# A change to a kernel

A Trainium2 kernel in Tile. Each change is traced through the code before it is run; then its result is given, and at the end why.

## The inputs

From the reference program:

~~~python
D_MODEL = 1024
BATCH = 1
SEQ = 1024
DEPTH = 2
N_MIXERS = 2
N_DIFF = (DEPTH + 1) // 2
N_GLA = DEPTH // 2
DIFF_HEADS = 8
DIFF_HEAD_DIM = 64
DIFF_V_DIM = 2 * DIFF_HEAD_DIM
DIFF_WIDTH = DIFF_HEADS * 2 * DIFF_HEAD_DIM
ROPE_THETA = 10000.0
Q_BLOCK = 128
LAMBDA_INIT_STD = 0.1
GLA_HEADS = 4
GLA_KEY_DIM = D_MODEL // 2
GLA_VAL_DIM = D_MODEL
GLA_DK = GLA_KEY_DIM // GLA_HEADS
GLA_DV = GLA_VAL_DIM // GLA_HEADS
GLA_GATE_RANK = 16
GLA_GATE_TEMP = 16.0
GLA_CHUNK = 64
D_FF = 2816
CONV_WIDTH = 3
NORM_EPS = 1e-6
kernel_name = 'hybrid_diffattn_gla_convffn'
_drawn_inputs = setup_inputs
def setup_inputs(seed: int = 0) -> dict:
    key = jax.random.key(seed)
    ks = jax.random.split(key, 20)
    f32 = jnp.float32
    def w(k, shape, fan_in):
        return jax.random.normal(k, shape, f32) * (fan_in ** -0.5)
    def gain(k, shape):
        return 1.0 + 0.01 * jax.random.normal(k, shape, f32)
    return {
        'x': jax.random.normal(ks[0], (BATCH, SEQ, D_MODEL), f32),
        'norm_mix': gain(ks[1], (DEPTH, D_MODEL)),
        'norm_ffn': gain(ks[2], (DEPTH, D_MODEL)),
        'norm_final': gain(ks[3], (D_MODEL,)),
        'diff_w_qkv': w(ks[4], (N_DIFF, D_MODEL, 3 * DIFF_WIDTH), D_MODEL),
        'diff_w_o': w(ks[5], (N_DIFF, DIFF_WIDTH, D_MODEL), DIFF_WIDTH),
        'diff_lambda': LAMBDA_INIT_STD * jax.random.normal(ks[6], (N_DIFF, 4, DIFF_HEAD_DIM), f32),
        'diff_subln': gain(ks[7], (N_DIFF, DIFF_V_DIM)),
        'gla_w_in': w(ks[8], (N_GLA, D_MODEL, 2 * GLA_KEY_DIM + 2 * GLA_VAL_DIM), D_MODEL),
        'gla_w_a1': w(ks[9], (N_GLA, D_MODEL, GLA_GATE_RANK), D_MODEL),
        'gla_w_a2': w(ks[10], (N_GLA, GLA_GATE_RANK, GLA_KEY_DIM), GLA_GATE_RANK),
        'gla_b_a': 0.1 * jax.random.normal(ks[11], (N_GLA, GLA_KEY_DIM), f32),
        'gla_norm': gain(ks[12], (N_GLA, GLA_DV)),
        'gla_w_o': w(ks[13], (N_GLA, GLA_VAL_DIM, D_MODEL), GLA_VAL_DIM),
        'ffn_w_up': w(ks[14], (DEPTH, D_MODEL, 2 * D_FF), D_MODEL),
        'ffn_conv_w': w(ks[15], (DEPTH, CONV_WIDTH, 2 * D_FF), CONV_WIDTH),
        'ffn_conv_b': 0.01 * jax.random.normal(ks[16], (DEPTH, 2 * D_FF), f32),
        'ffn_w_down': w(ks[17], (DEPTH, D_FF, D_MODEL), D_FF),
    }
def setup_inputs(seed=0):
    import zlib
    import numpy as np
    out = dict(_drawn_inputs(seed))
    spreads = {}
    factors = {'norm_mix': 3.114,
     'norm_ffn': 5.679,
     'norm_final': 35.906,
     'diff_subln': 5.497,
     'gla_norm': 64.0,
     'ffn_conv_b': 5.743,
     'gla_b_a': 2.875}
    for name, (base, spread) in spreads.items():
        noise = np.random.default_rng([zlib.crc32(name.encode()), seed]).standard_normal(out[name].shape)
        drawn = base * np.exp(spread * noise) if base else spread * noise
        out[name] = __import__('jax').numpy.asarray(drawn.astype(out[name].dtype))
    for name, factor in factors.items():
        out[name] = (out[name] * factor).astype(out[name].dtype)
    return out
~~~

## The kernel

This version passes the check below. Parts that the changes do not touch are left out, as marked.

~~~python
# ... lines 1 to 5 stand in the diff
from concourse import mybir
from concourse._compat import with_exitstack
F32 = mybir.dt.float32
F32R = mybir.dt.float32r
I32 = mybir.dt.int32
AF = mybir.ActivationFunctionType
ALU = mybir.AluOpType
PSUM = bass.MemoryType.PSUM
DRAM = bass.MemoryType.DRAM
P = 128
D = 1024
T = 1024
NT = T // P
KT = D // P
EPS = 1e-6
HEADS = 8
# ... lines 22 to 24 left out
GH = 4
# ... lines 26 to 30 left out
FF = 2816
NF = FF // P
# ... lines 33 to 36 left out
def trunk(ctx, tc, x, norm_mix, norm_ffn, norm_final, wqk, wv, w_o, lam_in, subln,
# ... lines 38 to 40 left out
    const = ctx.enter_context(tc.tile_pool(name="const", bufs=1))
    wpool = ctx.enter_context(tc.tile_pool(name="wpool", bufs=2))
    small = ctx.enter_context(tc.tile_pool(name="small", bufs=4))
    slots = ctx.enter_context(tc.tile_pool(name="slots", bufs=1))
    psb = ctx.enter_context(tc.tile_pool(name="psb", bufs=2, space=PSUM))
    psm = ctx.enter_context(tc.tile_pool(name="psm", bufs=4, space=PSUM))
    dram = ctx.enter_context(tc.tile_pool(name="dram", bufs=1, space=DRAM))
# ... lines 48 to 54 left out
    XH = const.tile([P, KT, T], F32R, name="XH")
    XL = const.tile([P, KT, T], F32R, name="XL")
    o_scr = dram.tile([2 * HEADS, P, T], F32, name="o_scr")
    h_scr = dram.tile([NT, P, D], F32, name="h_scr")
    r_scr = dram.tile([2, NT, P, D], F32, name="r_scr")
    g_scr = dram.tile([2, NF, P, T], F32, name="g_scr")
    def f32(ap):
        return ap.bitcast(F32)
    def slot(i, name, dt=F32, shape=None):
        return slots.tile(shape or [P, 1024], dt, name=name, tag=f"s{i}")
    class Ring:
        def __init__(self, ids, dt=F32):
            self.ids, self.n, self.dt = ids, 0, dt
        def __call__(self, name, shape=None, dt=None):
            i = self.ids[self.n % len(self.ids)]
            self.n += 1
            return slot(i, name, dt or self.dt, shape)
    def mm_ps(name):
        return psm.tile([P, 512], F32, name=name, tag="mm")
    def big_ps(name):
        return psb.tile([P, 1024], F32, name=name, tag="big")
    last_load = []
    def staged(src):
        st = wpool.tile([P, 1024], F32, name="st", tag="st", bufs=3)
        last_load.append(nc.sync.dma_start(st, src))
        return st
    order, loaded = [], []
    def prefetch(eng_lo=None):
        while len(loaded) < 2 and order and order[0] is not None:
            s = order.pop(0)
            loaded.append((s, split_w(s, eng_lo)))
    def load_w(src, eng_lo=None):
        prefetch(eng_lo)
        s, w = loaded.pop(0)
        assert str(s) == str(src), (s, src)
        return w
    def split_w(src, eng_lo=None):
        st = staged(src)
        hi, lo = (wpool.tile([P, 1024], F32R, name="w" + z, tag="w" + z, bufs=2) for z in "hl")
# ... lines 94 to 109 stand in the diff
            mm3(ps, wh[:, k, :], wl[:, k, :], XH[:, k, half(hf)], XL[:, k, half(hf)],
                k == 0, k == KT - 1)
    def project_tok(ps, w2, t):
        for k in range(KT):
            wh, wl = (z.rearrange("p (k c) -> p k c", k=4) for z in w2[k // 4])
            tok = slice(t * P, (t + 1) * P)
            mm3(ps, XH[:, k, tok], XL[:, k, tok], wh[:, k % 4, :], wl[:, k % 4, :],
                k == 0, k == KT - 1)
    def half(hf):
        return slice(512 * hf, 512 * hf + 512)
    def load_gain(src):
        return staged(src.broadcast_to([P, D]))
    def norm_scale(src, hn, gain):
        ss = small.tile([P, 1], F32, name="ss")
        nc.scalar.activation(hn, src, AF.Square, accum_out=ss)
        ms = small.tile([P, 1], F32, name="ms")
        nc.vector.tensor_scalar(ms, ss, 1.0 / D, EPS, op0=ALU.mult, op1=ALU.add)
        rs = small.tile([P, 1], F32, name="rs")
        nc.gpsimd.tensor_tensor(rs, ms, mhalf, op=ALU.pow)
        nc.vector.scalar_tensor_tensor(hn, src, rs, gain, op0=ALU.mult, op1=ALU.mult)
        return hn
    def norm_halves(src, hn, gain):
        ss = small.tile([P, 2], F32, name="ss2")
        for dh in range(2):
            nc.scalar.activation(hn[:, half(dh)], src[:, half(dh)], AF.Square, scale=D ** -0.5,
                                 accum_out=ss[:, dh:dh + 1])
        ms = small.tile([P, 1], F32, name="ms")
        nc.vector.scalar_tensor_tensor(ms, ss[:, 0:1], EPS, ss[:, 1:2], op0=ALU.add, op1=ALU.add)
        rs = small.tile([P, 1], F32, name="rs")
        nc.gpsimd.tensor_tensor(rs, ms, mhalf, op=ALU.pow)
        for dh in range(2):
            nc.vector.scalar_tensor_tensor(hn[:, half(dh)], src[:, half(dh)], rs, gain[:, half(dh)],
                                           op0=ALU.mult, op1=ALU.mult)
        return hn
    def norm_to_X(hn, t):
        for g in range(2):
            pt = mm_ps("pt")
            for j in range(4):
                k = 4 * g + j
                nc.tensor.transpose(pt[:, j * P:(j + 1) * P], hn[:, k * P:(k + 1) * P], ident)
            pv = pt.rearrange("p (a b) -> p a b", a=4)
            dst = (slice(None), slice(4 * g, 4 * g + 4), slice(t * P, (t + 1) * P))
            nc.scalar.copy(XH[dst], pv)
            nc.vector.tensor_tensor(XL[dst], pv, f32(XH[dst]), op=ALU.subtract)
    class Blocks:
        def __init__(self, layer):
            self.tmp = TMP[layer]
            self.s = {n: [[slot(S_SLOTS[layer][n][2 * z + i], f"{n}{z}{i}", F32R, [P, 2, 512]) for i in range(2)]
                          for z in range(2)] for n in ("S2", "S3", "S4")}
        def parts(self, n):
            if n in self.s:
                return [[(2 * i, z) for i, z in enumerate(p)] for p in self.s[n]]
            d, tok = {"A11": (0, 0), "A12": (4, 0), "A22": (4, 1), "S1": (0, 1)}[n]
            return [[(0, X[:, d:d + 4, half(tok)])] for X in (XH, XL)]
        def operand(self, n, z, k):
            views = self.parts(n)[z]
            first, v = views[k // 2 if len(views) == 2 else 0]
            return v[:, k - first, :]
        def put(self, n, src, t):
            pt = mm_ps("pt")
            for k in range(4):
                nc.tensor.transpose(pt[:, k * P:(k + 1) * P], src[:, k * P:(k + 1) * P], ident)
            pv = pt.rearrange("p (a b) -> p a b", a=4)
            tok = slice(t * P, (t + 1) * P)
            for (k, hi), (_, lo) in zip(*self.parts(n)):
# ... lines 175 to 196 stand in the diff
            norm_to_X(*waiting.pop(0))
    def split_rows(src, i):
        hl = slot(i, "hl", F32R, [P, 2, 512])
        nc.vector.tensor_copy(hl[:, 0, :], src)
        nc.vector.tensor_tensor(hl[:, 1, :], src, f32(hl[:, 0, :]), op=ALU.subtract)
        return hl
    def rstd_rows(hl, y, tmp, n):
        ss = mm_ps("ssp")
        nc.tensor.matmul(ss, lhsT=ones, rhs=hl[:, 0, :], start=True, stop=False)
        nc.tensor.matmul(ss, lhsT=ones, rhs=hl[:, 1, :], start=False, stop=True)
        nc.vector.tensor_scalar(tmp, ss, 1.0 / n, EPS, op0=ALU.mult, op1=ALU.add)
        nc.scalar.activation(y, tmp, AF.Ln)
        nc.scalar.activation(y, y, AF.Exp, scale=-0.5)
# ... lines 210 to 232 stand in the diff
               {"S2": (14, 15, 16, 17), "S3": (6, 7, 2, 21), "S4": (12, 13, 27, 11)})
    UP_W = ((0, 20, 10, 12, 13, 26, 6), (0, 4, 26, 10, 24, 25, 22))
    UP_T = (7, 23)
    UP_C = ((8, 9, 7), (8, 9, 23))
    UP_U = ((4, 3, 5), (19, 3, 20))
    UP_R = ((1, 21), (1, 5))
    UP_R2 = ((2,), (18,))
    RES2 = ((14, 15, 16, 17, 18, 19, 22, 11), (14, 15, 16, 17, 6, 7, 2, 12))
    DOWN = (((0, 20, 10, 12), (13, 26, 6, 25), (24, 23, 27, 2), (1, 21, 8, 9)),
            ((0, 4, 26, 10), (24, 25, 22, 21), (13, 27, 11, 18), (1, 5, 8, 9)))
    class OutProjection:
        def __init__(self, layer, w_out, base, res_src):
            self.layer = layer
# ... lines 246 to 251 stand in the diff
                self.g[k] = slot(ih, "gh", F32R), slot(il, "gl", F32R)
# ... lines 253 to 301 stand in the diff
        def start(self):
            self.fetch(0)
            r1 = self.raw[0][0]
            self.block(0, "B11", r1[:, half(0)])
            self.block(0, "B21", r1[:, half(1)])
        def fetch(self, f):
            raw = self.raw[f] = [wpool.tile([P, 1024], F32, name="st", tag="st", bufs=3) for _ in range(3 if f else 2)]
            nc.sync.dma_start(raw[0], wup[self.layer, f])
            nc.sync.dma_start(raw[1], wup[self.layer, NF + f])
        def block(self, f, n, src):
            i, places = self.n % 11, UP_W[self.layer]
            self.n += 1
            tag = "w" + "hl"[(i - 7) % 2]
            w = (slot(places[i], f"uw{i}", F32R) if i < 7 else
                 wpool.tile([P, 1024], F32R, name=tag, tag=tag, bufs=2))
            nc.scalar.copy(w[:, half(0)], src)
            nc.gpsimd.tensor_tensor(w[:, half(1)], src, f32(w[:, half(0)]), op=ALU.subtract)
            self.w[f, n] = w
        def sums(self, f):
            if not f:
                self.raw[0].append(slot(UP_T[self.layer], "ut"))
            r1, r2, t = self.raw[f]
            one, two, sub = half(0), half(1), ALU.subtract
            nc.vector.tensor_tensor(t[:, one], r2[:, two], r1[:, one], op=sub)
            nc.vector.tensor_tensor(t[:, two], r2[:, one], t[:, one], op=sub)
            nc.vector.tensor_tensor(r2[:, two], r2[:, one], r2[:, two], op=sub)
            if f:
                self.block(f, "B11", r1[:, one])
                self.block(f, "B21", r1[:, two])
            self.block(f, "T2", t[:, two])
            nc.vector.tensor_tensor(t[:, two], r1[:, two], t[:, two], op=sub)
            self.block(f, "T3", r2[:, two])
        def others(self, f):
            _, r2, t = self.raw.pop(f)
# ... lines 336 to 355 stand in the diff
            product(x, f, "A11", "B11", True)
            nc.scalar.copy(rv[:, one], x)
            if f:
                third(f - 1)
            product(y, f, "A12", "B21", True)
            nc.vector.tensor_tensor(cg[:, one], y, rv[:, one], op=ALU.add)
            U[f] = x, rv, cg, cu
        def middle(f):
            x, rv, cg, cu = U[f]
            z = big_ps("ps_z")[:, one]
            U[f] += z,
            r2 = r2_ring("r2")[:, one]
            product(x, f, "S2", "T2", False)
            nc.scalar.copy(rv[:, two], x)
            product(z, f, "S3", "T3", True)
            product(x, f, "S1", "T1", False)
            nc.scalar.copy(r2, x)
            nc.vector.tensor_tensor(cu[:, two], z, r2, op=ALU.add)
        def third(f):
            x, _, _, cu, _ = U[f]
            product(x, f, "S4", "B22", False)
            nc.scalar.copy(cu[:, one], x)
        def end(f):
            _, rv, cg, cu, z = U.pop(f)
            product(z, f, "A22", "T4", False)
            nc.vector.tensor_tensor(cg[:, two], z, rv[:, two], op=ALU.add)
            b, a = u_ring("b"), u_ring("a")
            for u, c, n in ((b, cu, NF + f), (a, cg, f)):
                nc.scalar.activation(u, c, AF.Identity, bias=cv[:, n, 3:4], scale=cv[:, n, 2:3])
                nc.vector.scalar_tensor_tensor(u[:, 1:], c[:, :T - 1], cv[:, n, 1:2], u[:, 1:],
                                               op0=ALU.mult, op1=ALU.add)
                nc.vector.scalar_tensor_tensor(u[:, 2:], c[:, :T - 2], cv[:, n, 0:1], u[:, 2:],
                                               op0=ALU.mult, op1=ALU.add)
            nc.scalar.activation(a, a, AF.Silu)
            nc.vector.tensor_tensor(a, a, b, op=ALU.mult)
            nc.sync.dma_start(g_scr[layer, f], a)
        up.sums(0)
        up.others(0)
        up.fetch(1)
        for f in range(NF):
# ... lines 396 to 401 stand in the diff
            if f + 1 < NF:
                up.others(f + 1)
            if f + 2 < NF:
                up.fetch(f + 2)
        third(NF - 1)
        end(NF - 1)
        if order:
            order.pop(0)
        res, pairs = [], {}
# ... lines 411 to 427 stand in the diff
                    down(f)
            for t in range(NT):
                accumulate_tile(res, t, [pairs[f] for f in fs])
        for f in range(NF - 3, NF):
            if f not in pairs:
                down(f)
        gain = load_gain(gain_src)
        prefetch()
        hn_ring = Ring(HN[layer])
        for t in range(NT):
            accumulate_tile(res, t, [pairs[f] for f in range(NF - 3, NF)])
            flush(1)
            last = layer == 1 and t == NT - 1
            after(t, (norm_halves if last else norm_scale)(res[t], hn_ring("hn"), gain), res)
    temps = Ring([8, 10])
    def rope_stack_units(h, st, parts=False):
        roped, vt = [temps("qr"), temps("kr")], temps("vt")
        sh = slot(12, "sh")
        QL = slot(9 + 2 * (h % 2), "ql", F32R)
        QH = [slot(4 * (h % 2) + m, f"qh{m}", F32R) for m in range(2)]
        KS = [slot(4 * (h % 2) + 2 + m, f"ks{m}", F32R) for m in range(2)]
        vh, vl = (slot(18 + i, "v" + "hl"[i], F32R) for i in range(2))
        st[h] = QH, QL, KS, vh, vl
        W = {}
        lo, up = slice(0, 64), slice(64, 128)
        def rope(s, hf):
            ps = mm_ps("psq")
# ... lines 455 to 458 left out
            nc.vector.tensor_tensor(r, ps, st["cos"][:, cols], op=ALU.mult)
            nc.gpsimd.tensor_tensor(sh[:, cols], sh[:, cols], st["sin"][:, cols], op=ALU.mult)
            nc.gpsimd.tensor_tensor(r, r, sh[:, cols], op=ALU.add)
        def dma(dst, src):
            nc.sync.dma_start(f32(dst), f32(src))
        def stack_q():
            nc.scalar.copy(QH[0], roped[0])
            nc.gpsimd.tensor_tensor(QL, roped[0], f32(QH[0]), op=ALU.subtract)
            dma(QH[1][up], QH[0][up])
            dma(QH[1][lo], QH[0][up])
            dma(QH[0][up], QH[0][lo])
        def stack_k():
            kl = slot(12, "kl", F32R)
            nc.scalar.copy(KS[0], roped[1])
            nc.gpsimd.tensor_tensor(kl, roped[1], f32(KS[0]), op=ALU.subtract)
            dma(KS[1][up], KS[0][up])
            dma(KS[1][lo], kl[up])
            dma(KS[0][up], kl[lo])
        def value(hf):
            ps = mm_ps("psv")
            project_T(ps, W[2], hf)
            nc.scalar.copy(vt[:, half(hf)], ps)
        def value_T():
            for g in range(2):
                ps = mm_ps("psw")
# ... lines 484 to 486 left out
                nc.vector.tensor_tensor(vl[:, half(g)], ps, f32(vh[:, half(g)]), op=ALU.subtract)
        def load(s):
            W[s] = load_w((wqk[2 * h], wqk[2 * h + 1], wv[h])[s], nc.vector if h == 0 else None)
# ... lines 490 to 496 left out
        for name, i, src in (("cos", 20, cos_t), ("sin", 21, sin_t), ("mask", 22, causal)):
# ... lines 498 to 514 left out
    def attention(st, proj, value_T):
# ... lines 516 to 519 left out
        def scores(h, i):
            w = (i + 1) * P
            QH, QL, KS, _, _ = st[h]
            qt = slice(i * P, (i + 1) * P)
            rc = small.tile([P, 2], F32, name="rc")
            sums = small.tile([P, 2], F32, name="sums")
            places = (p_place(h, i),) if w <= 512 else (p_place(h, i), 25)
# ... lines 527 to 541 left out
            for m in range(2):
# ... lines 543 to 547 left out
                nc.scalar.activation(pm[:, :w], pm[:, :w], AF.Exp, bias=nmax, scale=-1.0,
                                     accum_out=sums[:, m:m + 1])
# ... lines 550 to 557 left out
        def transposes(h, i, a):
# ... lines 559 to 561 left out
            for j0 in range(0, i + 1, 4):
# ... lines 563 to 567 left out
                ah, al = (z[:, :n, b * P:(b + 1) * P] for z in aT[h, g][j0 // 4])
# ... lines 569 to 571 left out
        def values(h, g):
# ... lines 573 to 575 left out
            vh, vl = st[h][3:]
            nj = 2 * g + 2
            for j in range(nj):
                ah, al = aT[h, g][j // 4]
                q0 = P if j == nj - 1 else 0
                js = slice(j * P, (j + 1) * P)
                mm3(o[:, q0:], vh[:, js], vl[:, js], ah[:, j % 4, q0:], al[:, j % 4, q0:],
# ... lines 583 to 585 left out
        def finish(h, hf):
            o = oT[h]
            a = slot(13, "sq", F32, [P, 2, 512])
            nc.scalar.activation(a[:, 0, :], o, AF.Square)
            on = slot(27, "on")[:, :512]
            nc.scalar.mul(on, o, st["sub"])
            hl = split_rows(a[:, 0, :], 26)
            def rest():
                y = a[:, 1, :]
                rstd_rows(hl, y, a[:, 0, :], P)
                nc.vector.tensor_tensor(y, on, y, op=ALU.mult)
                if h == HEADS - 1:
                    proj.put(h, half(hf), y)
                else:
                    nc.sync.dma_start(o_scr[h, :, half(hf)], y)
            later.append(rest)
        pend, later = [], []
        def drain():
            while pend:
                h, i, a = pend.pop(0)
# ... lines 606 to 608 left out
        for h in range(HEADS):
            units = rope_stack_units(h + 1, st) if h + 1 < HEADS else proj.first_units()
            next_v = units.pop() if h + 1 < HEADS else None
            for i in range(NT):
                a = scores(h, i)
                for _ in range((UNITS, UNITS_FIRST, UNITS_LAST)[0 if 0 < h < HEADS - 1 else 1 if h == 0 else 2][i]):
                    if units:
                        units.pop(0)()
                while later:
                    later.pop(0)()
                drain()
                if i == 0 and value_T is not None:
                    value_T()
                pend.append((h, i, a))
            for u in units:
                u()
                while later:
# ... lines 626 to 633 stand in the diff
        st0 = wpool.tile([P, 1024], F32, name="st", tag="st", bufs=3).bitcast(I32)
        mv = st0[:, :len(LEVELS) * P].rearrange("p (a b) -> p a b", a=len(LEVELS))
        nc.sync.dma_start(mv, lvl_mask)
        nc.gpsimd.tensor_copy(masks, mv)
        gn = const.tile([P, 2], F32, name="gn")
        nc.sync.dma_start(gn, gnorm)
        ba = const.tile([P, GH], F32, name="ba")
        nc.sync.dma_start(ba, gba)
        a2s = wpool.tile([P, 1024], F32, name="st", tag="st", bufs=3)[:, :GH * DK]
        for i in range(P // 16):
            nc.sync.dma_start(a2s[16 * i:16 * i + 16], ga2)
        a2 = slot(25, "a2", F32R)[:, :GH * DK]
        nc.vector.tensor_copy(a2, a2s)
        nc.vector.tensor_tensor(a2[64:128], a2s[64:128], f32(a2[64:128]), op=ALU.subtract)
        z1 = slot(22, "z1", F32R)
        q, k, b, vs, sr, fac = {}, {}, {}, {}, {}, {}
        d_ring = Ring([8, 9, 10, 11])
        def gates():
            st = wpool.tile([P, 1024], F32, name="st", tag="st", bufs=3)
            a1f = st[:, :KT * 16].rearrange("p (k c) -> p k c", k=KT)
            nc.sync.dma_start(a1f, ga1)
            a1 = wpool.tile([P, 1024], F32R, name="wh", tag="wh", bufs=2).rearrange("p (k c) -> p k c", k=KT)
            av = a1.rearrange("p k (n z c) -> p k n z c", n=4, z=2)
            for n in range(4):
                nc.vector.tensor_copy(av[:, :, n, 0], a1f)
                nc.vector.tensor_tensor(av[:, :, n, 1], a1f, f32(av[:, :, n, 0]), op=ALU.subtract)
            for hf in range(2):
                ps = mm_ps("psz")
                for kk in range(KT):
                    nc.tensor.matmul(ps, lhsT=a1[:, kk, :], rhs=XH[:, kk, half(hf)], start=kk == 0, stop=False)
                    nc.tensor.matmul(ps, lhsT=a1[:, kk, :], rhs=XL[:, kk, half(hf)], start=False, stop=kk == KT - 1)
                z = z1[:, half(hf)]
                nc.scalar.copy(z, ps)
                for n in (32, 96):
                    nc.vector.tensor_tensor(z[n:n + 32], ps[n:n + 32], f32(z[n:n + 32]), op=ALU.subtract)
        def qk_units(hd):
            q[hd], k[hd] = slot(2 * (hd % 2), "q"), slot(2 * (hd % 2) + 1, "k")
            W = {}
            def unit(s, hf):
                if hf == 0:
                    W[s] = load_w(gqk[2 * hd + s])
                ps = mm_ps("psq")
                project_T(ps, W[s], hf)
                if s == 0:
                    nc.scalar.mul(q[hd][:, half(hf)], ps, DK ** -0.5)
                else:
                    nc.scalar.copy(k[hd][:, half(hf)], ps)
                flush()
            return [lambda s=s, hf=hf: unit(s, hf) for s in range(2) for hf in range(2)]
        def r_units(hd):
            sr[hd] = [slot(6 + e, "r") for e in range(2)]
            W = {}
            def unit(e, hf):
                if hf == 0:
                    W[e] = load_w(gr[2 * hd + e])
                ps = mm_ps("psr")
                project_T(ps, W[e], hf)
                last = nc.scalar.activation(sr[hd][e][:, half(hf)], ps, AF.Silu)
                if e == 1 and hf == 1:
                    with tc.issue_after(getattr(last, "ins", last)):
                        nc.scalar.preload_act_table_set("natural_log_exp_and_others")
            return [lambda e=e, hf=hf: unit(e, hf) for e in range(2) for hf in range(2)]
        def v_units(hd):
            vs[hd] = [[slot(14 + 2 * i + hf, "v" + "hl"[i], F32R, [P, 4, DV]) for hf in range(2)] for i in range(2)]
            W = []
            def unit(t):
                if t == 0:
                    W.extend(load_w(gv[2 * hd + i]) for i in range(2))
                ps = mm_ps("psv")
                project_tok(ps[:, :DV], W, t)
                vh, vl = (z[t // 4][:, t % 4, :] for z in vs[hd])
                nc.scalar.copy(vh, ps[:, :DV])
                nc.vector.tensor_tensor(vl, ps[:, :DV], f32(vh), op=ALU.subtract)
            return [lambda t=t: unit(t) for t in range(NT)]
        def decay(hd):
            b[hd] = slot(4 + hd % 2, "b")
            bb, e = b[hd], slot(12, "e")
# ... lines 711 to 723 left out
        def level_units(hd):
            acc = slot(24, "acc")
            av = acc.rearrange("p (c i) -> p c i", c=NCH)
            qq, kk, bb = q[hd], k[hd], b[hd]
# ... lines 728 to 738 left out
            def prepare(m):
                d = d_ring("d")
                def blocks(z):
                    return z.rearrange("p (n w) -> p n w", w=2 * m)
                bv, dv = blocks(bb), blocks(d)
                mid = bv[:, :, m - 1:m].broadcast_to([P, T // (2 * m), m])
                nc.vector.tensor_tensor(dv[:, :, :m], mid, bv[:, :, :m], op=ALU.subtract)
                nc.vector.tensor_tensor(dv[:, :, m:], bv[:, :, m:], mid, op=ALU.subtract)
                nc.scalar.activation(d, d, AF.Exp, scale=1.0 / 16)
                nc.gpsimd.tensor_tensor(dv[:, :, :m], dv[:, :, :m], blocks(kk)[:, :, :m], op=ALU.mult)
                nc.vector.tensor_tensor(dv[:, :, m:], dv[:, :, m:], blocks(qq)[:, :, m:], op=ALU.mult)
                return d
            def put(n, d):
                ps = big_ps("psl")
                pv, dv = (z.rearrange("p (c i) -> p c i", c=NCH) for z in (ps, d))
                ks, qs = slice(0, P - LEVELS[n]), slice(LEVELS[n], P)
                if n > 2:
                    ks = qs = slice(0, P)
                for c in range(NCH):
                    nc.tensor.matmul(pv[ks, c, qs], lhsT=dv[:, c, ks], rhs=dv[:, c, qs], start=True, stop=True)
                if n == 0:
                    nc.vector.tensor_copy(av[ks, :, qs], pv[ks, :, qs])
                else:
                    nc.vector.copy_predicated(av[ks, :, qs], masks[ks, n:n + 1, qs].broadcast_to([ks.stop, NCH, P - qs.start]),
                                              pv[ks, :, qs])
# ... lines 764 to 776 left out
        def inside(hd, av):
            EH, EL = (slot(18 + i, "e" + "hl"[i], F32R, [P, 4, 2, P]) for i in range(2))
# ... lines 779 to 784 left out
        def cross(hd, A):
            EH, EL, _ = A
# ... lines 787 to 820 left out
        def outputs(hd, hf, A, S):
            EH, EL, O = A
# ... lines 823 to 855 left out
        def run(units, n=1):
            for _ in range(n):
                if units:
                    units.pop(0)()
# ... lines 860 to 866 left out
        for hd in range(GH):
            vu = nxt
            av, diagonal, prepare, put = level_units(hd)
            diagonal()
            ds = []
            for n, m in enumerate(LEVELS):
                ds.append(prepare(m))
                if n >= 1:
                    put(n - 1, ds[n - 1])
                run(vu)
            put(len(LEVELS) - 1, ds[-1])
            run(vu, NT)
            last = hd == GH - 1
            nxt = r_units(hd) + (proj.first_units() if last else qk_units(hd + 1))
            across(hd)
            A = inside(hd, av)
# ... lines 883 to 886 left out
            S = slot(21, "S", F32, [P, 3, DV])
# ... lines 888 to 891 left out
            if not last:
                decay(hd + 1)
            run(nxt, 2)
            rest = finish(hd, 0, outputs(hd, 0, A, S))
            run(nxt, 2)
            rest()
            rest = finish(hd, 1, outputs(hd, 1, A, S))
            run(nxt, 1)
            if not last:
                nxt = v_units(hd + 1)
                run(nxt, 2)
            else:
                run(nxt, 3)
            rest()
            if last:
                run(nxt, NT)
# ... lines 908 to 914 stand in the diff
                order += [gv[2 * hd], gv[2 * hd + 1]]
                order += [gr[2 * hd], gr[2 * hd + 1]]
                order += [gqk[2 * hd + 2], gqk[2 * hd + 3]] if hd + 1 < GH else []
    st = {}
    x_ring, h_ring = Ring([14, 15, 16, 17, 0, 1, 2, 3]), Ring([4, 5, 6, 7])
    xts = []
    for t in range(NT):
        xts.append(x_ring("xt"))
        nc.sync.dma_start(xts[t], x[t * P:(t + 1) * P, :])
        if t == 0:
            nc.sync.dma_start(ident, ident_in)
            gain = load_gain(norm_mix[0:1, :])
        if t == 3:
            prefetch(nc.vector)
    attention_consts(st)
    load, rope, stack_q, stack_k, value, value_T = rope_stack_units(0, st, True)
    for t in range(NT):
        norm_to_X(norm_scale(xts[t], h_ring("hn0"), gain), t)
        if t == 3:
            load(0)
            rope(0, 0)
        if t == 5:
            load(1)
            rope(1, 0)
    rope(0, 1)
    rope(1, 1)
    stack_q()
    load(2)
    value(0)
    stack_k()
    value(1)
# ... lines 946 to 964 stand in the diff
    quad, r = pos // 32, pos % 32
    freq = 16 * quad + r % 16
    inv = (1.0 / (ROPE_THETA ** (np.arange(0, 64, 2, dtype=np.float64) / 64))).astype(f4)
    ang = (np.arange(T, dtype=f4)[None, :] * inv[freq][:, None]).astype(np.float64)
    sign = np.where(r < 16, -1.0, 1.0)[:, None]
    cos = np.tile(np.cos(ang), (2, 1)).astype(f4)
    sin = np.tile(np.sin(ang) * sign, (2, 1)).astype(f4)
# ... lines 972 to 975 left out
    for n, m in enumerate(LEVELS):
        masks[:, n, :] = (j // (2 * m) == i // (2 * m)) & (j % (2 * m) < m) & (i % (2 * m) >= m)
    return cos, sin, causal, masks, np.eye(P, dtype=f4)
# ... lines 979 to 981 left out
def _units(w):
    s = _stationary(w)
    s[NF:] = np.concatenate([s[NF:, :, 512:], s[NF:, :, :512]], axis=2)
# ... lines 985 to 993 left out
def _layout(a):
    order = _rope_order()
    wq = a["diff_w_qkv"][0]
    qk = _stationary(wq[:, :2048]).reshape(2, HEADS, P, KT, P)[..., order]
# ... lines 998 to 1002 left out
    cw = cw.reshape(2, 4, 2 * NF, P).transpose(0, 3, 2, 1)
    cos, sin, causal, masks, eye = _constants()
    return {
        "x": a["x"][0], "norm_mix": a["norm_mix"], "norm_ffn": a["norm_ffn"],
        "norm_final": a["norm_final"][None, :],
# ... lines 1008 to 1020 left out
def kernel(**inputs):
# ... lines 1022 to 1025 left out
    for name, a in _layout({k: np.asarray(v) for k, v in inputs.items()}).items():
        a = np.ascontiguousarray(a)
        arrays[f"in_{name}_dram"] = a
        args.append(nc.dram_tensor(f"in_{name}_dram", a.shape, mybir.dt.from_np(a.dtype), kind="ExternalInput").ap())
    args.append(nc.dram_tensor("out_0_dram", (T, D), F32, kind="ExternalOutput").ap())
# ... lines 1031 to 1034 left out
~~~

## The check

Each version is built for the chip and then run in the instruction-level simulator with its race detector on. The run must end, and the outputs must be finite and agree with the reference within bounds. A version can fail by a data race, a semaphore race, a deadlock, NaN or inf, wrong values, a read of memory that it has not written, or a refusal by the build. The simulator fills memory that was never written with NaN and refuses most reads of bytes that still belong to an earlier tile. Tile gives a tile its slot at its first write; tiles of one tag take their slots in the order in which the code first writes them, while other ready work may be reordered; a deadlock over slots is found when the kernel is built. The race detector takes semaphore waits and drains, with what follows from them, as order. Queue order serves between TensorE's matmuls and transposes, except in the row-tile case below; on another engine it does not order a compute instruction's write after an earlier compute instruction's read, whatever the distance. It also counts as data races, when nothing orders them, two engines on one PSUM bank and 32-partition quadrant, reads included; two matmuls from different row tiles of one tiling mode into one bank and quadrant; and two Pool instructions in which different Q7 cores both read or both write the same 16 partitions, the cores being counted from each operand's start partition. A wait on an engine's compute instruction covers its earlier compute instructions. Most reads of SBUF or PSUM bytes last written under another tensor's name are refused, padding included.

## Change 1, to the kernel above

~~~diff
--- before.py
+++ after.py
@@ -1,5 +1,5 @@
 import math
-from contextlib import ExitStack, nullcontext
+from contextlib import ExitStack, contextmanager, nullcontext
 import numpy as np
 import concourse.bass as bass
 import concourse.tile as tile
@@ -94,16 +94,21 @@
         nc.scalar.copy(hi, st)
         (eng_lo or nc.gpsimd).tensor_tensor(lo, st, f32(hi), op=ALU.subtract)
         return hi, lo
-    def load_split(src, ih, il, name, eng_lo=None):
-        st = staged(src)
+    def split(st, ih, il, name, eng_lo=None):
         h, lo = slot(ih, name + "h", F32R), slot(il, name + "l", F32R)
         nc.scalar.copy(h, st)
         (eng_lo or nc.gpsimd).tensor_tensor(lo, st, f32(h), op=ALU.subtract)
         return h, lo
+    queue = []
+    @contextmanager
+    def in_order(new=False):
+        with tc.issue_after(queue[-1]) if queue and not new else nullcontext():
+            yield
+        queue[:] = [next(i for i in reversed(nc.cur_bb.bb.instructions) if i.engine == mybir.EngineType.PE)]
     def mm3(ps, ah, al, bh, bl, first, last, **kw):
         nc.tensor.matmul(ps, lhsT=ah, rhs=bh, start=first, stop=False, **kw)
         nc.tensor.matmul(ps, lhsT=ah, rhs=bl, start=False, stop=False, **kw)
-        return nc.tensor.matmul(ps, lhsT=al, rhs=bh, start=False, stop=last, **kw)
+        nc.tensor.matmul(ps, lhsT=al, rhs=bh, start=False, stop=last, **kw)
     def project_T(ps, w, hf):
         wh, wl = (z.rearrange("p (k c) -> p k c", k=KT) for z in w)
         for k in range(KT):
@@ -175,22 +180,22 @@
                 ks = pv[:, k:k + hi.shape[1], :]
                 nc.scalar.copy(hi[:, :, tok], ks)
                 nc.vector.tensor_tensor(lo[:, :, tok], ks, f32(hi[:, :, tok]), op=ALU.subtract)
-        def add(self, h0, h1, t):
+        def first_row(self, h0, t):
+            for i, n in enumerate(("A11", "A12")):
+                self.put(n, h0[:, half(i)], t)
+        def sums(self, h0, h1, t):
             a11, a12, a21, a22 = h0[:, half(0)], h0[:, half(1)], h1[:, half(0)], h1[:, half(1)]
             tmp = slot(self.tmp, "tmp")
             s3, s2 = tmp[:, half(0)], tmp[:, half(1)]
             eng = nc.vector if t == 3 else nc.gpsimd
-            self.put("A11", a11, t)
             nc.gpsimd.tensor_tensor(s3, a11, a21, op=ALU.subtract)
-            self.put("A12", a12, t)
             eng.tensor_tensor(a21, a21, a22, op=ALU.add)
             eng.tensor_tensor(s2, a21, a11, op=ALU.subtract)
-            self.put("A22", a22, t)
             nc.gpsimd.tensor_tensor(a11, a12, s2, op=ALU.subtract)
-            self.put("S2", s2, t)
-            self.put("S3", s3, t)
-            self.put("S1", a21, t)
-            self.put("S4", a11, t)
+            return (("A22", a22), ("S2", s2), ("S3", s3), ("S1", a21), ("S4", a11))
+        def others(self, blocks, t):
+            for n, src in blocks:
+                self.put(n, src, t)
     waiting = []
     def flush(lag=0):
         while len(waiting) > lag:
@@ -210,23 +215,28 @@
         nc.vector.scalar_tensor_tensor(tmp, tmp, -0.5, y, op0=ALU.mult, op1=ALU.mult)
         nc.vector.tensor_tensor(tmp, tmp, y, op=ALU.mult)
         nc.vector.scalar_tensor_tensor(y, tmp, 1.5, y, op0=ALU.add, op1=ALU.mult)
-    def accumulate_tile(res, t, pairs, res_src=None):
-        old = res[t]
-        if old is None:
-            old = res[t] = slot(RES[1][t], f"res{t}")
-            nc.sync.dma_start(old, res_src(t))
+    def accumulate_tiles(res, ts, pairs):
+        ps = [mm_ps("pacc") for _ in range(2 * len(ts))]
+        for n, ((gh, gl), (wh, wl)) in enumerate(pairs):
+            for i, p in enumerate(ps):
+                tok, dh = slice(ts[i // 2] * P, (ts[i // 2] + 1) * P), i % 2
+                mm3(p, gh[:, tok], gl[:, tok], wh[:, half(dh)], wl[:, half(dh)],
+                    n == 0, n == len(pairs) - 1)
+        for i, p in enumerate(ps):
+            r, dh = res[ts[i // 2]], i % 2
+            nc.vector.tensor_tensor(r[:, half(dh)], p, r[:, half(dh)], op=ALU.add)
+    def accumulate_tile(res, t, pairs):
         for dh in range(2):
             ps = mm_ps("pacc")
             for n, ((gh, gl), (wh, wl)) in enumerate(pairs):
                 tok = slice(t * P, (t + 1) * P)
                 mm3(ps, gh[:, tok], gl[:, tok], wh[:, half(dh)], wl[:, half(dh)],
                     n == 0, n == len(pairs) - 1)
-            nc.vector.tensor_tensor(res[t][:, half(dh)], ps, old[:, half(dh)], op=ALU.add)
+            nc.vector.tensor_tensor(res[t][:, half(dh)], ps, res[t][:, half(dh)], op=ALU.add)
     RES = ((0, 1, 2, 3, 20, 21, 4, 5), (0, 1, 18, 3, 4, 5, 19, 20))
-    G_SLOTS = ({0: (8, 9), 1: (10, 12), 2: (22, 25), 3: (11, 24), 4: (23, 27), 5: (10, 12), 6: (13, 26), 7: (6, 7)},
-               {0: (8, 9), 1: (26, 10), 2: (2, 21), 3: (12, 13), 4: (27, 11), 5: (26, 10), 6: (24, 25), 7: (22, 23)})
-    W_SLOTS = ({2: (14, 15), 3: (16, 17), 4: (18, 19), 5: (8, 9)},
-               {2: (14, 15), 3: (16, 17), 4: (6, 7), 5: (8, 9)})
+    G_SLOTS = ({0: (8, 9), 1: (10, 12), 2: (11, 22), 3: (23, 24), 4: (25, 14), 5: (10, 12), 6: (13, 26), 7: (6, 7)},
+               {0: (8, 9), 1: (26, 10), 2: (2, 21), 3: (27, 12), 4: (11, 13), 5: (26, 10), 6: (24, 25), 7: (22, 23)})
+    W_SLOTS = ({4: (15, 16), 5: (8, 9)}, {2: (14, 15), 3: (16, 17), 5: (8, 9)})
     HN = ((2, 4, 3), (18, 19, 3))
     TMP = (5, 20)
     S_SLOTS = ({"S2": (14, 15, 16, 17), "S3": (18, 19, 22, 25), "S4": (11, 24, 23, 27)},
@@ -246,6 +256,7 @@
             self.slots, self.w_slots = G_SLOTS[layer], W_SLOTS[layer]
             self.w_out, self.base, self.res_src = w_out, base, res_src
             self.res, self.g, self.pairs = [None] * NT, {}, {}
+            self.raw, self.late = {}, []
         def put(self, k, cols, y):
             if k not in self.g:
                 ih, il = self.slots[k]
@@ -253,49 +264,88 @@
             gh, gl = self.g[k]
             nc.scalar.copy(gh[:, cols], y)
             nc.vector.tensor_tensor(gl[:, cols], y, f32(gh[:, cols]), op=ALU.subtract)
+        def stage(self, k):
+            if k not in self.g and k not in self.raw:
+                self.raw[k] = [staged(o_scr[self.base + k])] + ([staged(self.w_out[k])] if k in self.w_slots else [])
         def prepare(self, ks):
             for k in ks:
-                g = self.g.get(k) or load_split(o_scr[self.base + k], *self.slots[k], "g", nc.vector)
-                w = load_split(self.w_out[k], *self.w_slots[k], "w", nc.vector if k % 2 else None) if k in self.w_slots else load_w(self.w_out[k])
+                self.stage(k)
+                g = self.g.get(k)
+                if g is None:
+                    g = split(self.raw[k].pop(0), *self.slots[k], "g", None if k == 2 else nc.vector)
+                if k in self.w_slots:
+                    w = split(self.raw[k].pop(0) if k in self.raw else staged(self.w_out[k]), *self.w_slots[k], "w")
+                else:
+                    w = load_w(self.w_out[k])
                 self.pairs[k] = g, w
         def first_units(self):
+            early = range(6) if self.base == 0 else (0, 1, 4, 5, 3)
+            late = (6, 7) if self.base == 0 else (2, 6, 7)
+            def load(t):
+                self.res[t] = slot(RES[self.layer][t], f"res{t}")
+                nc.sync.dma_start(self.res[t], self.res_src(t))
             def begin():
                 with tc.issue_after(last_load[-1].ins):
-                    for t in range(NT) if self.base == 0 else (0, 1, 3, 4, 5):
-                        self.res[t] = slot(RES[self.layer][t], f"res{t}")
-                        nc.sync.dma_start(self.res[t], self.res_src(t))
+                    for t in early:
+                        load(t)
                 self.prepare((0, 1))
-            return ([begin]
-                    + [lambda t=t: accumulate_tile(self.res, t, [self.pairs[0], self.pairs[1]], self.res_src)
-                       for t in (range(NT) if self.base == 0 else (0, 1, 4, 5, 3, 2, 6, 7))])
+            def unit(t):
+                if t in late:
+                    load(t)
+                accumulate_tile(self.res, t, [self.pairs[0], self.pairs[1]])
+                if t == early[-1]:
+                    self.stage(2)
+                if t == late[0]:
+                    self.prepare((2,))
+            return [begin] + [lambda t=t: unit(t) for t in (*early, *late)]
         def rest(self, gain_src, up):
             layer, res = self.layer, self.res
-            self.prepare((2, 3, 4))
-            for t in (2, 6, 3, 7, 0, 4, 1, 5):
-                accumulate_tile(res, t, [self.pairs[k] for k in (2, 3, 4)])
+            self.prepare((3, 4))
+            pairs = [self.pairs[k] for k in (2, 3, 4)]
+            for n, t in enumerate((2, 6, 3, 7, 0, 4, 1, 5)):
+                if n != 1:
+                    with in_order(n == 0):
+                        (accumulate_tiles(res, (2, 6), pairs) if n == 0 else accumulate_tile(res, t, pairs))
+                if n == 1:
+                    while self.late:
+                        with in_order():
+                            self.late.pop(0)()
                 if t % 4 > 1:
                     nc.sync.dma_start(r_scr[layer, t], res[t])
             self.prepare((5, 6, 7))
             gain = load_gain(gain_src)
             X, hn = Blocks(layer), Ring(HN[layer])
-            done = []
+            pairs = [self.pairs[k] for k in (5, 6, 7)]
             def tile(t):
-                accumulate_tile(res, t, [self.pairs[k] for k in (5, 6, 7)])
+                with in_order():
+                    accumulate_tile(res, t, pairs)
                 nc.sync.dma_start(r_scr[layer, t], res[t])
                 h = norm_scale(res[t], hn("hn"), gain)
                 if t % 4 < 2:
                     res[t + 2] = slot(RES[layer][t], f"res{t + 2}")
                     nc.sync.dma_start(res[t + 2], r_scr[layer, t + 2])
                 return h
+            blocks = None
             for t in range(4):
                 if t == 3:
                     up.start()
                 h0 = tile(t)
-                while done:
-                    X.add(*done.pop(0))
-                done.append((h0, tile(t + 4), t))
-            X.add(*done.pop(0))
-            return X
+                if t:
+                    with in_order():
+                        X.first_row(done[0], t - 1)
+                    blocks = X.sums(*done, t - 1)
+                h1 = tile(t + 4)
+                if t:
+                    with in_order():
+                        X.others(blocks, t - 1)
+                done = h0, h1
+            with in_order():
+                X.first_row(done[0], 3)
+            blocks = X.sums(*done, 3)
+            def last():
+                with in_order():
+                    X.others(blocks, 3)
+            return X, last
     class UpWeights:
         def __init__(self, layer):
             self.layer, self.raw, self.n, self.w = layer, {}, 0, {}
@@ -336,20 +386,19 @@
             self.block(f, "T1", t[:, half(0)])
             self.block(f, "B22", r2[:, half(0)])
             self.block(f, "T4", t[:, half(1)])
-    def ffn(layer, X, up, gain_src, after):
+    def ffn(layer, X, last_blocks, up, gain_src, after):
         cv = const.tile([P, 2 * NF, 4], F32, name="cv", tag="cv")
         nc.sync.dma_start(cv, conv[layer])
         c_ring, u_ring, r_ring, r2_ring = (Ring(z[layer]) for z in (UP_C, UP_U, UP_R, UP_R2))
         one, two = half(0), half(1)
         def product(ps, f, a, b, first):
             w = up.w.pop((f, b))
-            with tc.issue_after(behind.pop()) if behind else nullcontext():
+            with in_order():
                 for k in range(4):
                     hi, lo = (slice(z * 512 + k * P, z * 512 + (k + 1) * P) for z in range(2))
-                    last = mm3(ps, w[:, hi], w[:, lo], X.operand(a, 0, k), X.operand(a, 1, k),
-                               first and k == 0, k == 3, skip_group_check=not first)
-            behind.append(last.ins)
-        U, behind = {}, []
+                    mm3(ps, w[:, hi], w[:, lo], X.operand(a, 0, k), X.operand(a, 1, k),
+                        first and k == 0, k == 3, skip_group_check=not first)
+        U = {}
         def begin(f):
             x, y, rv = mm_ps("ps_x"), mm_ps("ps_y"), r_ring("rv")
             cg, cu = c_ring("cg"), c_ring("cu")
@@ -396,6 +445,8 @@
             begin(f)
             if f:
                 end(f - 1)
+            else:
+                last_blocks()
             if f + 1 < NF:
                 up.sums(f + 1)
             middle(f)
@@ -411,17 +462,22 @@
         for t in range(NT):
             res.append(slot(RES2[layer][t], f"res{t}"))
             nc.sync.dma_start(res[t], r_scr[layer, t])
+        def places(f):
+            n = f % 6
+            if n < 4:
+                return [slot(i, z, F32R) for i, z in zip(DOWN[layer][n], ("gh", "gl", "wdh", "wdl"))]
+            return [z[:, 2 * (n - 4) + i, :] for i in range(2) for z in (XH, XL)]
         def down(f):
-            gh, gl, wh, wl = (slot(i, n, F32R) for i, n in zip(DOWN[layer][f % 4], ("gh", "gl", "wdh", "wdl")))
+            gh, gl, wh, wl = places(f)
             for hi, lo, src in ((wh, wl, wdn[layer, f]), (gh, gl, g_scr[layer, f])):
                 st = staged(src)
                 nc.scalar.copy(hi, st)
                 nc.gpsimd.tensor_tensor(lo, st, f32(hi), op=ALU.subtract)
             pairs[f] = (gh, gl), (wh, wl)
-        groups = [(0,)] + [(f, f + 1) for f in range(1, NF - 3, 2)]
+        groups = [(0, 1), (2, 3, 4)] + [(f, f + 1) for f in range(5, NF - 3, 2)]
         assert groups[-1][-1] == NF - 4
-        down(0)
-        down(1)
+        for f in range(3):
+            down(f)
         for fs in groups:
             for f in fs:
                 if f not in pairs:
@@ -626,8 +682,7 @@
                     later.pop(0)()
             if h + 1 == HEADS:
                 drain()
-                while later:
-                    later.pop(0)()
+                proj.late = later
             value_T = next_v
     def gla(proj):
         masks = slot(23, "masks", I32, [P, len(LEVELS), P])
@@ -908,7 +963,7 @@
     for h in range(HEADS):
         order += [wqk[2 * h], wqk[2 * h + 1], wv[h]]
     for layer, w_out in enumerate((w_o, g_o)):
-        order += [w_out[k] for k in (0, 1, 6, 7)] + [None]
+        order += [w_out[k] for k in ((0, 1, 2, 3, 6, 7), (0, 1, 4, 6, 7))[layer]] + [None]
         if layer == 0:
             order += [gqk[0], gqk[1]]
             for hd in range(GH):
@@ -946,19 +1001,19 @@
     proj = OutProjection(0, w_o, 0, lambda t: x[t * P:(t + 1) * P, :])
     attention(st, proj, value_T)
     up = UpWeights(0)
-    blocks = proj.rest(norm_ffn[0:1, :], up)
+    X, last_blocks = proj.rest(norm_ffn[0:1, :], up)
     def keep(t, hn, res):
         nc.sync.dma_start(h_scr[t], res[t])
         waiting.append((hn, t))
-    ffn(0, blocks, up, norm_mix[1:2, :], keep)
+    ffn(0, X, last_blocks, up, norm_mix[1:2, :], keep)
     proj2 = OutProjection(1, g_o, HEADS, lambda t: h_scr[t])
     gla(proj2)
     up = UpWeights(1)
-    blocks = proj2.rest(norm_ffn[1:2, :], up)
+    X, last_blocks = proj2.rest(norm_ffn[1:2, :], up)
     def store(t, hn, res):
         for cols in (half(0), half(1)) if t == NT - 1 else (slice(0, D),):
             nc.sync.dma_start(out[t * P:(t + 1) * P, cols], hn[:, cols])
-    ffn(1, blocks, up, norm_final, store)
+    ffn(1, X, last_blocks, up, norm_final, store)
 def _constants():
     f4 = np.float32
     pos = np.arange(64)
~~~

### Trace

1. The hunks in order.
   - Imports: `contextmanager` is added.
   - `load_split` becomes `split`, which takes an already staged tile. `in_order` and `queue` are new. `mm3` no longer returns its last matmul.
   - `Blocks.add` is cut into `first_row`, `sums` and `others`, the puts all on PSUM tag `mm`.
   - `accumulate_tiles` is new and holds four `mm` banks at once. `accumulate_tile` no longer loads residuals. G_SLOTS and W_SLOTS change.
   - `OutProjection`: `raw`, `late` and `stage` are new (tag `st`, 3 buffers). `first_units` and `rest` are reordered, and the last blocks come back as a closure.
   - `ffn`: products go through `in_order`, and `last_blocks()` runs after `begin(0)`.
   - Down projection: `places(f)` cycles over 6 sets, four from DOWN plus two inside XH and XL. Groups become (0,1), (2,3,4), (5,6), …, (17,18).
   - `attention` leaves its last `later` entries in `proj.late`. `order` gains weights 2 and 3 in layer 0 and weight 4 in layer 1.

2. `st` slots in layer 0, around `stage`.
   - `load_w(w0)` prefetches w0 and w1. `load_w(w1)` then prefetches w2, whose `wh` copy waits for pair 0.
   - `stage(2)` takes a second `st`. `load_w(w2)` prefetches w3, the third.
   - Does anything needed to free them want a fourth? Raw 2 goes to slots 11 and 22, held by `QL` of head 7 and `mask` until the last scores, which use no `st`. w2 and w3 wait for the eight accumulations of pairs 0 and 1, which use none either.
   - Next come o3, w6, o4 and w4. w6 stays until pair 2 ends, while o4 and w4 use the other two buffers and leave for (25,14) and (15,16). This closes.

3. `late`. The deferred `rest` closures keep slots 13, 26 and 27. Pairs 2, 3 and 4 use 11, 22, 23, 24, 25, 14, 15 and 16, so `accumulate_tiles(res, (2, 6), pairs)` needs none of the three. Pair 6 takes (13,26) in `prepare((5, 6, 7))`, after the closures are emitted. Key 7 is already in `self.g`, so it is not staged. The four `pacc` banks carry separate groups, so no `first_mm` clears another's bits.

4. Values in `Blocks`. `first_row` transposes a11 and a12 before `sums` overwrites a11 with `a12 - s2`. A22, S2, S3, S1 and S4 are read in `others`, after the sums. The values match the old ones.
   - In layer 0, hn goes to slots 2, 4, 3, 2, 4, 3, 2, 4. Tile 5's hn (slot 2) waits for `others(blocks, 0)`, which the PE chain puts after accumulate(5) only, and accumulate(5) does not need that hn. No cycle.
   - At the end slots 2, 4 and 5 live until `last_blocks`. `begin(0)` takes 1, 8 and 9, and `up` takes 0, 20, 10, 12, 13, 26, 6 and 7. Slot 2 is next asked for by `r2_ring` in `middle(0)`, after `last_blocks()`. Clear.

5. PSUM in `ffn`. `x` and `y` of `begin(0)` take two `mm` banks, `y` only until the add into `cg`, and the five puts of `last_blocks` can pass through the others. `product(x, f, "A11", ...)` and A12 need only `first_row` output, complete by then. Clear.

6. `in_order` takes the last PE instruction of the current block and hands it to `issue_after`. Whether the object found there is accepted rests on the builder; the old code passed `last.ins`, and nothing printed contradicts the new form.

7. `places` inside XH and XL. Set 4 is `XH[:,0], XL[:,0], XH[:,1], XL[:,1]`, and set 5 uses indices 2 and 3, each [P,1024] in F32R. These writes follow the products that read A11 and S1, in the same tensor, so the tracked dependency orders them. `f32(hi)` reads bytes just written under XH. f=16 and f=17 are the last users (16%6=4, 17%6=5), and `norm_to_X` rewrites XH after their accumulations. Clear.

8. The DOWN sets of the last three.
   - Old code used f%4: 19→3, 20→0, 21→1. Set 2 was not among them.
   - New code uses f%6: 19→1, 20→2, 21→3. Set 2 in layer 0 is `(24, 23, 27, 2)`, so f=20 places `wdl` in slot 2.
   - `HN = ((2, 4, 3), ...)` makes the first `hn_ring("hn")` of the final loop slot 2 as well. Can hn of t=0 get it in time?

9. The final loop in layer 0: `accumulate_tile(res, t, [pairs[f] for f in range(NF - 3, NF)])`, then `flush(1)`, then the norm.
   - Every trip t=0..7 reads pair 20's `wl` as `bl` in `mm3`. Slot 2 is therefore released only after accumulate(7).
   - hn(0)'s first write, the Square activation in `norm_scale`, waits for that release. A wait alone would only be slow, so the next question is whether accumulates 1..7 depend on hn(0).
   - t=0: two `pacc`, nothing flushed, `keep` gives waiting=[0].
   - t=1: two `pacc`; `flush(1)` with length 1 does nothing. hn(1) goes to slot 4, and waiting=[0,1].
   - t=2: two `pacc`; `flush(1)` with length 2 calls `norm_to_X(hn0, 0)`. It takes `pt = mm_ps("pt")` on tag `mm`, and its first write is a transpose that reads hn(0).
   - t=3: `accumulate_tile` takes the next `mm` tiles. Tiles of one tag are first written in code order, so `pacc` of t=3 cannot be first written before that `pt`.

10. The chain closes. `pt(hn0)` needs hn(0). hn(0) needs slot 2, which needs accumulate(7)'s read of `wdl` of f=20. accumulate(7)'s `pacc`, like those of t=3 to 6, must be first written after `pt(hn0)`. Reordering other ready work cannot break this, since both links are slot rules: release after all accessors, and first writes in order within a tag.
    - Neither neighbour set does this. Sets 1 and 3 are (13,26,6,25) and (1,21,8,9), with none of 2, 4 or 3.

11. Layer 1, for comparison. Set 2 is `(13, 27, 11, 18)` and HN starts with 18, so hn(0) again waits for accumulate(7). `store` issues only DMAs and puts nothing in `waiting`, so no `mm` tile stands between. It is slow but not circular. Only layer 0 locks.

12. Weighing. Steps 2 to 7 found no race, unwritten read or wrong value. Step 10 does not depend on timing: it follows from f%6, the slot lists and the `flush(1)` position, and the build finds it while assigning slots, before any run. The forecast is a deadlock over slot 2 and tag `mm` at the end of the first feed-forward layer. The remaining doubt is the builder's acceptance in step 6, which would show even earlier.

Verdict before the run: it deadlocks (chance of passing: 8 in 100).

### Result

The version deadlocked.

~~~text
DeadlockException: Deadlock detected!
Tile masks_10607 (needed by I-10610, InstTensorCopy from kernel.py::692) is waiting for a slot of tag 's23' of pool 'slots' (bufs=1); all of that tag's slots are held by gl_10238.
Tile st_10710 (needed by I-10711, InstDMACopy from kernel.py::79) is waiting for a slot of tag 'st' (without tag= or offset=, a tile's tag is its name) of pool 'wpool' (bufs=3); all of that tag's slots are held by st_10261, st_10608, st_10615.
Tile a2_10624 (needed by I-10625, InstTensorCopy from kernel.py::701) is waiting for a slot of tag 's25' of pool 'slots' (bufs=1); all of that tag's slots are held by wdl_10228.
Tile hn_10297 (needed by I-10299, InstActivation from kernel.py::129) is waiting for a slot of tag 's2' of pool 'slots' (bufs=1); all of that tag's slots are held by wdl_10240.
If the tiles on a line above must be live at the same time, raise bufs= for their tag or give some of them another tag.
  line 1086, in kernel: with tile.TileContext(nc, schedule_with_timeline_sim=True) as tc:
~~~

## Trying a fix

Step 10 found this cycle: `hn_10297` waits for tag `s2`, held by `wdl_10240` of f=20. The waits for `s23` (`gl_10238`), `s25` (`wdl_10228`) and `st` are downstream of the stuck accumulations. The norm ring needs slots outside every DOWN set and RES2; layer 0's `UP_U` ones, 4, 3 and 5, qualify.

~~~diff
--- before.py
+++ after.py
@@ -490,5 +490,5 @@
         gain = load_gain(gain_src)
         prefetch()
-        hn_ring = Ring(HN[layer])
+        hn_ring = Ring(UP_U[layer])
         for t in range(NT):
             accumulate_tile(res, t, [pairs[f] for f in range(NF - 3, NF)])
~~~

Slots 4, 3, 5 in layer 0 and 19, 3, 20 in layer 1 were last held by `u_ring` tiles, which end with the products, so hn(0) no longer waits for accumulate(7). Layer 0 leaves hn(6) in 4 and hn(7) in 3 until a flush in `gla`; slot 4 was already held so, and `k[1]` takes 3 only later. The main risk is a second slot cycle in layer 1, which the build had not reached; recounting printed slots shows none. Chance of passing: 81 in 100.

The patched version passed the check.

The patched version passed, so the slot cycle is gone and layer 1 builds as well; it was not run on a chip. The patch cures the fault, adds no order that the run shows, and gives up no part of the change. "needs slots outside every DOWN set" is too strong: set 0, `(0, 20, 10, 12)`, belongs to none of the last three units. "which end with the products" is loose as well: the last use of an `a` tile is the store `nc.sync.dma_start(g_scr[layer, f], a)`, which does not depend on the final accumulations, so the conclusion about hn(0) stands. The call that first gives slot 4 to `b[0]` in `gla` is not printed; that it comes late enough rests on the passed run. Giving f=20 another place for `wdl` would also break the cycle.

## Why change 1 failed

The rule that decides the case is that tiles of one tag are first written in code order, joined to the rule that a slot is released only after its last reader. `HN` and `DOWN` share slot 2 with nothing in the code to keep their lifetimes apart. Before the change f%4 gave the last three units sets 3, 0 and 1, which contain none of the three slots of `HN` in layer 0, so the overlap was harmless there.

On a chip. The build stops while the instructions are being ordered, so no program exists and nothing reaches a chip.

The trace in hindsight. The real cause was reached, and steps 8 to 10 decided it. One detail of step 2 is false: `load_w` keeps one weight ahead, so w0 is already prefetched at the load of `wv[7]`, and `load_w(w0)` prefetches only w1; the count of `st` buffers that follows stands. Step 6 rested on the builder accepting the object passed to `issue_after`; the stop over slots showed that it is accepted, and the patched version passed with it. The same pass bears out the values and races that steps 2 to 5 and 7 cleared. Step 11's claim that layer 1 is slow but not circular was never run with its old ring: the patched version starts that ring on slot 19 and no longer uses 18.

To carry over. When a change alters how many slot sets a loop cycles through, recompute which set its last trips occupy and compare those slots with every ring first written while they are still read. Then check whether the waiting tile feeds a shared tag that the releasing instructions also need.
